# A change to a kernel

A Trainium2 kernel in raw Bass. Each change is traced through the code before it is run; then its result is given, and at the end why.

## The inputs

From the reference program:

~~~python
D_MODEL = 1024
BATCH = 1
SEQ = 512
DEPTH = 2
N_MIXERS = 2
N_CONV_LAYERS = (DEPTH + N_MIXERS - 1) // N_MIXERS
N_ATTN_LAYERS = DEPTH // N_MIXERS
NORM_EPS = 1e-6
CONV_WIDTH = 3
HEAD_DIM = 64
HEADS_PER_GROUP = D_MODEL // HEAD_DIM
DILATED_GROUPS = ((128, 1), (512, 4), (2048, 16))
N_ATTN_GROUPS = len(DILATED_GROUPS)
QKV_WIDTH = N_ATTN_GROUPS * 3 * HEADS_PER_GROUP * HEAD_DIM
ROPE_THETA = 10000.0
N_EXPERT_GROUPS = 4
EXPERTS_PER_GROUP = 4
N_EXPERTS = N_EXPERT_GROUPS * EXPERTS_PER_GROUP
FINE_TOP_K = 2
EXPERT_FF = D_MODEL // 2
kernel_name = "hybrid_shortconv_dilated_attn_hmoe"
_drawn_inputs = setup_inputs
def setup_inputs(seed: int = 0) -> dict:
    key = jax.random.key(seed)
    ks = jax.random.split(key, 20)
    f32 = jnp.float32
    nrm = lambda k, shape, s: jax.random.normal(k, shape, f32) * s
    d_s = D_MODEL ** -0.5
    return {
        "x": nrm(ks[0], (BATCH, SEQ, D_MODEL), 1.0),
        "positions": jnp.broadcast_to(jnp.arange(SEQ, dtype=jnp.int32), (BATCH, SEQ)),
        "norm_mix": 1.0 + nrm(ks[1], (DEPTH, D_MODEL), 0.05),
        "norm_ffn": 1.0 + nrm(ks[2], (DEPTH, D_MODEL), 0.05),
        "norm_final": 1.0 + nrm(ks[3], (D_MODEL,), 0.05),
        "conv_w_in": nrm(ks[4], (N_CONV_LAYERS, D_MODEL, 3 * D_MODEL), d_s),
        "conv_w": nrm(ks[5], (N_CONV_LAYERS, CONV_WIDTH, D_MODEL), CONV_WIDTH ** -0.5),
        "conv_w_out": nrm(ks[6], (N_CONV_LAYERS, D_MODEL, D_MODEL), d_s),
        "attn_w_qkv": nrm(ks[7], (N_ATTN_LAYERS, D_MODEL, QKV_WIDTH), d_s),
        "attn_w_o": nrm(ks[8], (N_ATTN_LAYERS, D_MODEL, D_MODEL), d_s),
        "w_coarse": nrm(ks[9], (DEPTH, D_MODEL, N_EXPERT_GROUPS), d_s),
        "b_coarse": nrm(ks[10], (DEPTH, N_EXPERT_GROUPS), 0.01),
        "w_fine": nrm(ks[11], (DEPTH, N_EXPERT_GROUPS, D_MODEL, EXPERTS_PER_GROUP), d_s),
        "b_fine": nrm(ks[12], (DEPTH, N_EXPERT_GROUPS, EXPERTS_PER_GROUP), 0.01),
        "w_gate": nrm(ks[13], (DEPTH, N_EXPERTS, D_MODEL, EXPERT_FF), d_s),
        "w_up": nrm(ks[14], (DEPTH, N_EXPERTS, D_MODEL, EXPERT_FF), d_s),
        "w_down": nrm(ks[15], (DEPTH, N_EXPERTS, EXPERT_FF, D_MODEL), EXPERT_FF ** -0.5),
    }
def setup_inputs(seed=0):
    import zlib
    import numpy as np
    out = dict(_drawn_inputs(seed))
    spreads = {}
    factors = {'b_coarse': 6.709, 'b_fine': 3.953}
    for name, (base, spread) in spreads.items():
        noise = np.random.default_rng([zlib.crc32(name.encode()), seed]).standard_normal(out[name].shape)
        drawn = base * np.exp(spread * noise) if base else spread * noise
        out[name] = __import__('jax').numpy.asarray(drawn.astype(out[name].dtype))
    for name, factor in factors.items():
        out[name] = (out[name] * factor).astype(out[name].dtype)
    return out
~~~

## The kernel

This version passes the check below. Parts that the changes do not touch are left out, as marked.

~~~python
from contextlib import ExitStack
import numpy as np
import concourse.bass as bass
from concourse import mybir
ALU = mybir.AluOpType
ACT = mybir.ActivationFunctionType
AX = mybir.AxisListType
F = mybir.dt.float32
FR = mybir.dt.float32r
BF = mybir.dt.bfloat16
I32 = mybir.dt.int32
P = 128
D = 1024
S = 512
NT = S // P
KD = D // P
FF = 512
KF = FF // P
NG, NPG = 4, 4
NE = NG * NPG
HD = 64
NATT = 3
KB = 1024
EPS = 1e-6
NEG = -1e30
CAND = NE * NT
MAX_ITEMS = NE + 2 * S // P
MIN_ITEMS = NE
ITEM_COLS = 32
KEYS = S + 2 * P
# ... lines 31 to 35 left out
def build(nc, x, positions, norm_mix, norm_ffn, norm_final, conv_w_in, conv_w, conv_w_out, attn_w_qkv,
# ... lines 37 to 52 left out
    with ExitStack() as ctx:
        base = -(-nc.sbuf_base // 64) * 64
        def at(name, shape, dt, off):
            return nc.alloc_sbuf_tensor_at(name, shape, dt, offset=base + int(off))
        A, B = 0, 16 * KB
        C = B + 32 * KB
        DR = C + 32 * KB
        E = DR + 24 * KB
        FG = E + int(72.25 * KB)
        G = FG + 16 * KB
# ... lines 63 to 65 left out
        xT_hi_all = at("xT_hi_all", [P, KD, S], FR, B)
        xT_lo_all = at("xT_lo_all", [P, KD, S], FR, B + 16 * KB)
# ... lines 68 to 85 left out
        hn = [at(f"hn{i}", [P, D], F, FG + 4 * KB * i) for i in range(2)]
        gain = at("gain", [P, D], F, FG + 8 * KB)
# ... lines 88 to 97 left out
        def temp(name, shape, dt=F):
            n = 4 * int(np.prod(shape[1:]))
            t = at(name, shape, dt, rt_off[0])
            rt_off[0] += -(-n // 32) * 32
            assert rt_off[0] <= E + int(56.25 * KB)
            return t
        g_off = [G]
        def keep(name, shape, dt=F):
            n = (2 if dt == BF else 4) * int(np.prod(shape[1:]))
            t = at(name, shape, dt, g_off[0])
# ... lines 108 to 125 stand in the diff
        rstd = keep("rstd", [P, NT])
        neghalf = keep("neghalf", [P, 1])
# ... lines 128 to 130 left out
        gates = keep("gates", [P, 2, NT])
# ... lines 132 to 134 left out
        dest_col = keep("dest_col", [P, 1], I32)
        items = keep("items", [1, ITEM_COLS + 2], I32)
# ... lines 137 to 143 stand in the diff
        def start_temp(name, shape, dt=F):
            t = at(name, shape, dt, s_off[0])
            s_off[0] += -(-4 * int(np.prod(shape[1:])) // 32) * 32
            return t
# ... lines 148 to 155 left out
        row_i = start_temp("row_i", [P, 1], I32)
        row_m = start_temp("row_m", [P, 1], I32)
# ... lines 158 to 190 stand in the diff
        ps = ctx.enter_context(nc.psum_tensor("ps", [P, 8, 512], F))
        def sem(name):
            return ctx.enter_context(nc.semaphore(name))
        gain_in = sem("gain_in")
        x_in = [sem(f"x_in{r}") for r in range(NT)]
        sp_passed, pool_passed, dve_passed = sem("sp_passed"), sem("pool_passed"), sem("dve_passed")
        pos_in, conv_in = sem("pos_in"), sem("conv_in")
        router_in = sem("router_in")
# ... lines 199 to 204 left out
        ssq_ready, rstd_ready, hn_ready, h_ready = sem("ssq_ready"), sem("rstd_ready"), sem("hn_ready"), sem("h_ready")
        x_turned, x_hi, x_lo = sem("x_turned"), sem("x_hi"), sem("x_lo")
# ... lines 207 to 211 left out
        hn_stored = [sem(f"hn_stored{i}") for i in range(2)]
        out_stored = [sem(f"out_stored{i}") for i in range(2)]
        rope_in, rope_added, qk_turned, qkT_ready, v_ready = (
            sem("rope_in"), sem("rope_added"), sem("qk_turned"), sem("qkT_ready"), sem("v_ready"))
        pads_cleared = sem("pads_cleared")
        q_padded, inverted, scaled = sem("q_padded"), sem("inverted"), sem("scaled")
        scored, masked, expd, p_turned, pt_a, pt_b, pv_done, o_stored = (
# ... lines 219 to 224 stand in the diff
            sem("pos_done"), sem("onehots"), sem("list_step"), sem("valid_ready"),
            sem("rank_done"), sem("item_oh_ready"), sem("items_done"))
        routed = sem("routed")
# ... lines 228 to 255 left out
        def _(sp):
# ... lines 257 to 276 left out
            def later_weights(l):
                with sp.Fori(0, NE - 2) as i:
                    gate_up(l, i + 1, 4, i)
# ... lines 280 to 286 stand in the diff
                    down(l, expert(i), 8, i)
# ... lines 288 to 296 left out
            def qkv_unit(j, rev, chunk):
                col = (chunk % NATT) * (3 * D) + (chunk // NATT) * 512 + (j % 6 // 2) * D
                dense(U_QKV + j, rev, w_qkv_v[:, 4 * (j % 2):4 * (j % 2) + 4, bass.ds(col, 512)])
# ... lines 300 to 309 stand in the diff
            for r in range(NT):
                sp.dma_start(h[:, r, :], x_v[:, r, :]).then_inc(x_in[r], 16)
                if r == 0:
# ... lines 313 to 323 stand in the diff
                dense(U_OUT + j, 0, w_out_v[:, 4 * (j % 2):4 * (j % 2) + 4, 512 * (j // 2):512 * (j // 2) + 512])
            def store_rows(first):
                for r in range(NT):
                    sp.wait_ge(hn_ready, first + r + 1)
# ... lines 328 to 364 left out
        def _(pool):
            steps = [0]
            def after(ins):
                steps[0] += 1
                ins.then_inc(pool_step, 1)
                pool.wait_ge(pool_step, steps[0])
            def rstd_tile(first, r):
                pool.wait_ge(ssq_ready, first + r + 1)
                after(pool.tensor_scalar(msq[:, r:r + 1], ssq[:, r:r + 1], 1.0 / D, EPS, ALU.mult, ALU.add))
                pool.tensor_tensor(rstd[:, r:r + 1], msq[:, r:r + 1], neghalf[:, :], ALU.pow).then_inc(rstd_ready, 1)
            def rstd_tiles(first):
                for r in range(NT):
                    rstd_tile(first, r)
            after(pool.memset(ident[:, :], 0.0))
            after(pool.affine_select(out=ident[:, :], in_=ident[:, :], compare_op=ALU.not_equal, fill=1.0, base=0,
                                     pattern=[[-1, P]], channel_multiplier=1))
            pool.memset(ones[:, :], 1.0)
# ... lines 382 to 394 stand in the diff
            pool.iota(dest_id[:, :, :], pattern=[[S, 2], [P, NT]], base=-2 * S, channel_multiplier=1, allow_small_or_imprecise_dtypes=True)
            pool.iota(cand_c[:, :], pattern=[[0, 1]], base=0, channel_multiplier=1, allow_small_or_imprecise_dtypes=True)
            pool.iota(row_i[:, :], pattern=[[0, 1]], base=0, channel_multiplier=1)
            pool.iota(dil0[:, :, :], pattern=[[0, 32], [1, 4]], base=0, channel_multiplier=0,
                      allow_small_or_imprecise_dtypes=True).then_inc(consts_ready, 1)
            rstd_tiles(0)
            after(pool.memset(mask[:, :, :], 0.0))
            for r in range(NT):
# ... lines 403 to 407 left out
                last = pool.affine_select(out=mask[:, r, S:S + P], in_=mask[:, r, S:S + P], compare_op=ALU.is_ge,
                                          fill=NEG, base=0, pattern=[[-1, P]], channel_multiplier=1)
            pool.wait_ge(rows_ready, 1)
            for r in range(NT):
                last = pool.affine_select(out=mask[:, r, S + P:KEYS], in_=dil[:, :, :].rearrange("p b q -> p (b q)"),
                                          compare_op=ALU.is_ge, fill=NEG, base=0, pattern=[[-1, P]],
                                          channel_multiplier=1)
# ... lines 415 to 421 stand in the diff
                for stored in hn_stored:
# ... lines 423 to 456 left out
            def rope_sum(g4):
                for r in range(NT):
                    pool.wait_ge(rope_in, g4 + r + 1)
# ... lines 460 to 466 stand in the diff
                with pool.Fori(0, NATT) as g:
# ... lines 468 to 471 left out
                pool.wait_ge(qkT_ready, s * 24 + 24 + 4)
# ... lines 473 to 479 stand in the diff
        def _(act):
# ... lines 481 to 484 left out
            def square(r, first, ready, count):
                act.wait_ge(ready, count)
                if first + r:
                    act.wait_ge(ssq_ready, first + r)
                act.activation(square_out[:, :], h[:, r, :], ACT.Square,
                               accum_out=ssq[:, r:r + 1]).then_inc(ssq_ready, 1)
            def turn_hi(stage, r):
                act.wait_ge(x_turned, 4 * min(stage, 3) + r + 1)
                act.activation(xT_hi_all[:, :, r * P:(r + 1) * P],
                               ps[:, 2 * r:2 * r + 2, :].rearrange("p a (k n) -> p (a k) n", n=P), ACT.Copy
                               ).then_inc(x_hi, 1)
            def squares_and_turn(stage, first, ready):
                for r in range(NT):
                    if r == NT - 1:
                        turn_hi(stage, 0)
                    square(r, first, *ready(r))
                for r in range(1, NT):
# ... lines 502 to 507 stand in the diff
                act.wait_ge(s["done"], rev * 6 + c + 1)
                act.activation(MW_hi[c % MSPLIT][:, :, :], m_raw[c % MRAW][:, :, :], ACT.Copy).then_inc(s["hi"], 1)
# ... lines 510 to 569 left out
            with act.Fori(0, 2) as c:
                for q in range(3):
                    hi(2 * q + 2, c)
                    for b in range(4):
# ... lines 574 to 576 left out
                        if q == 2:
                            act.wait_ge(gated, c * 4 + b + 1 + 4)
                            act.activation(mixT_hi[:, bass.ds(c * 4 + b, 1), :].rearrange("p a n -> p (a n)"),
                                           conv_o[:, b, :], ACT.Copy).then_inc(mix_hi, 1)
# ... lines 581 to 587 stand in the diff
            hi(U_QKV + 1)
# ... lines 589 to 636 left out
            for j in range(4):
                act.activation(xT_hi_all[:, 2 * j:2 * j + 2, :].rearrange("p a n -> p (a n)"), out_blocks(j), ACT.Copy
# ... lines 639 to 645 stand in the diff
                square(r, 16, h_ready, 12 + r + 1)
        @block.vector
        def _(dve):
            steps = [0]
            def after(ins):
                steps[0] += 1
                ins.then_inc(dve_step, 1)
                dve.wait_ge(dve_step, steps[0])
# ... lines 654 to 686 left out
            def turn_lo(stage, r):
                dve.wait_ge(x_hi, 4 * stage + r + 1)
                sl = slice(r * P, (r + 1) * P)
                dve.tensor_tensor(xT_lo_all[:, :, sl],
                                  ps[:, 2 * r:2 * r + 2, :].rearrange("p a (k n) -> p (a k) n", n=P),
                                  xT_hi_all[:, :, sl].bitcast(F), ALU.subtract).then_inc(x_lo, 1)
            def norm_and_turn(k, first, stage, made):
                for r in range(made, NT):
                    norm_row(k, first, r)
                    if r == NT - 1 and stage == 0:
                        lo(0)
                    if r >= 1:
# ... lines 699 to 799 stand in the diff
                dve.tensor_tensor(MW_lo[c % MSPLIT][:, :, :], m_raw[c % MRAW][:, :, :],
                                  MW_hi[c % MSPLIT][:, :, :].bitcast(F), ALU.subtract).then_inc(s["lo"], 1)
# ... lines 802 to 885 left out
            after(dve.tensor_scalar(row_m[:, :], row_i[:, :], 3, None, ALU.bitwise_and))
# ... lines 887 to 900 stand in the diff
                def link(ins, k):
                    ins.then_inc(dve_step, 1)
                    dve.wait_ge(dve_step, c * (4 * conv_chain) + (base_step + k + 1))
                for q in range(3):
# ... lines 905 to 929 left out
                    if q == 2:
                        for b in range(4):
# ... lines 932 to 934 left out
                            dve.tensor_tensor(dst, conv_o[:, b, :], src, ALU.subtract).then_inc(mix_lo, 1)
                    lo(2 * q + 3, c)
# ... lines 937 to 948 stand in the diff
            combine(0, 2, 8)
# ... lines 950 to 997 left out
            for j in range(4):
                dve.wait_ge(x_hi, 12 + j + 1)
                dve.tensor_tensor(xT_lo_all[:, 2 * j:2 * j + 2, :].rearrange("p a n -> p (a n)"), out_blocks(j),
                                  xT_hi_all[:, 2 * j:2 * j + 2, :].rearrange("p a n -> p (a n)").bitcast(F),
                                  ALU.subtract).then_inc(x_lo, 1)
            lo(54)
# ... lines 1004 to 1014 stand in the diff
        def _(pe):
            def turn_rows(first):
                for r in range(NT):
                    pe.wait_ge(hn_ready, first + r + 1)
                    for k in range(KD):
                        rows = hn[r % 2][:, k * P:(k + 1) * P]
                        ins = pe.transpose(ps[:, 2 * r + k // 4, (k % 4) * P:(k % 4 + 1) * P], rows, ident[:, :])
                    ins.then_inc(x_turned, 1)
            def project(u0, xh, xl, split, halves):
                for c in range(2):
                    for kh in range(2):
# ... lines 1026 to 1029 left out
                        for r in range(NT):
# ... lines 1031 to 1033 left out
                                              W_lo[u % 2][:, k, :], kh == 0 and k == 0, kh == 1 and k == 3)
                            if kh == 1 and r < NT - 1:
# ... lines 1036 to 1076 stand in the diff
                xl = xT_lo_all[:, 0:2, :].rearrange("p a (k n) -> p (a k) n", n=P)
# ... lines 1078 to 1142 left out
            with pe.Fori(0, 2) as c:
                for q in range(3):
                    for kh in range(2):
                        uc = 2 * q + kh
                        pe.wait_ge(split_lo, c * 6 + RAW + uc + 1)
                        for b in range(4):
# ... lines 1149 to 1155 left out
                            if kh == 1 and b < 3:
# ... lines 1157 to 1163 stand in the diff
            pe.sem_inc(v_ready, 4)
# ... lines 1165 to 1172 left out
            with pe.Fori(0, 2) as s:
# ... lines 1174 to 1231 left out
                for w in range(32):
# ... lines 1233 to 1239 left out
                    for n in range(6):
                        ins = pe.transpose(ps[:, 4 + n // 4, (n % 4) * P:(n % 4 + 1) * P],
                                           prob[w % 2][:, n * P:(n + 1) * P], ident[:, :])
# ... lines 1243 to 1249 stand in the diff
        "attn_w_o", "w_coarse", "b_coarse", "w_fine", "b_fine", "w_gate", "w_up", "w_down"]
# ... lines 1251 to 1263 left out
~~~

## The check

Each version is built for the chip and then run in the instruction-level simulator with its race detector on. The run must end, and the outputs must be finite and agree with the reference within bounds. A version can fail by a data race, a semaphore race, a deadlock, NaN or inf, wrong values, a read of memory that it has not written, or a refusal by the build. The simulator fills memory that was never written with NaN and refuses most reads of bytes that still belong to an earlier tile.

## Change 1, to the kernel above

~~~diff
--- before.py
+++ after.py
@@ -108,18 +108,24 @@
             g_off[0] += -(-n // 32) * 32
             return t
         ident = keep("ident", [P, P])
-        below = keep("below", [P, P])
+        ones_off = g_off[0]
         ones = keep("ones", [P, P])
         iota_f = keep("iota_f", [P, P])
         mask = keep("mask", [P, NT, KEYS], BF)
         cos_t = keep("cos_t", [P, NT, HD])
         sin_t = keep("sin_t", [P, NT, HD])
-        conv_rows = keep("conv_rows", [24, P])
         conv_c = keep("conv_c", [P, 24])
         wc_raw = keep("wc_raw", [P, KD, NG])
         wf_raw = keep("wf_raw", [P, NG, KD, NPG])
         wr2 = keep("wr2", [P, KD, 40], FR)
         wr = keep("wr", [P, KD, 20])
+        gain_p = keep("gain_p", [P, KD])
+        fold = keep("fold", [40, 20])
+        below_r = keep("below_r", [P, P], FR)
+        ones_r = at("ones_r", [P, P], FR, ones_off)
+        tie = keep("tie", [P, 16])
+        cand_at = keep("cand_at", [P, CAND])
+        earlier = keep("earlier", [CAND, CAND])
         bias_r = keep("bias_r", [P, 20])
         ssq = keep("ssq", [P, NT])
         msq = keep("msq", [P, NT])
@@ -137,7 +143,6 @@
         dest_id = keep("dest_id", [P, 2, NT])
         cand_j = keep("cand_j", [P, 1])
         cand_c = keep("cand_c", [P, 1])
-        rank4 = keep("rank4", [P, 4])
         exp512 = keep("exp512", [P, NE])
         assert base + g_off[0] <= nc.sbuf_usable_end, (base + g_off[0], nc.sbuf_usable_end)
         s_off = [E + int(56.25 * KB)]
@@ -158,33 +163,31 @@
         row_mf = start_temp("row_mf", [P, 1])
         dil = start_temp("dil", [P, 32, 4])
         dil0 = start_temp("dil0", [P, 32, 4])
-        lgT = at("lgT", [40, S], F, FG + 12 * KB)
+        below = start_temp("below", [P, P])
+        conv_rows = start_temp("conv_rows", [24, P])
+        cand_key = start_temp("cand_key", [P, CAND])
+        own_key = start_temp("own_key", [P, 1])
+        lgT = at("lgT", [40, S], F, E + int(48.25 * KB))
         lg = temp("lg", [P, NT, 20])
-        m1 = temp("m1", [P, NT])
-        m2 = temp("m2", [P, NT])
+        beats = at("beats", [P, NT * 5, 4, 4], F, FG + 8 * KB)
+        place = temp("place", [P, NT, 5, 4])
+        best = temp("best", [P, NT, 5])
         t4 = temp("t4", [P, NT, NG])
         oh_g = temp("oh_g", [P, NT, NG])
-        t16 = temp("t16", [P, NT, NG, NPG])
-        fsel = temp("fsel", [P, NT, NPG])
-        o1 = temp("o1", [P, NT, NPG])
-        o2 = temp("o2", [P, NT, NPG])
-        e1 = temp("e1", [P, NT, NG, NPG])
-        e2 = temp("e2", [P, NT, NG, NPG])
-        used = temp("used", [P, NT, NE])
+        e12 = temp("e12", [P, 2, NT, NE])
+        apart = temp("apart", [P, NT, NE])
+        used = temp("used", [P, NT, NE], FR)
+        slot_base = temp("slot_base", [P, NT, NE])
         row_count = temp("row_count", [P, NE])
-        row_counts = temp("row_counts", [P, NT, NE])
+        row_counts = temp("row_counts", [P, NE, NT], FR)
         ptop = temp("ptop", [P, NT])
         ex = temp("ex", [P, NT])
         rs = temp("rs", [P, NT])
-        slot_f = temp("slot_f", [P, 2, NT])
         slot_i = temp("slot_i", [P, 2, NT], I32)
         lane_i = temp("lane_i", [P, 2, NT], I32)
-        blk_i = temp("blk_i", [P, 2, NT], I32)
-        exp_i = temp("exp_i", [P, 2, NT], I32)
-        lane_f = temp("lane_f", [P, 2, NT])
         cand_f = temp("cand_f", [P, 2, NT])
-        lane_oh = [at(f"lane_oh{i}", [P, P], FR, FG + 14 * KB + 512 * i) for i in range(2)]
-        blk_oh = [temp(f"blk_oh{i}", [P, CAND], FR) for i in range(2)]
+        lane_oh = at("lane_oh", [P, 2, NT, P], FR, B + 28 * KB)
+        blk_oh = at("blk_oh", [P, 2, NT, CAND], FR, B + 26 * KB)
         valid = temp("valid", [P, 1])
         item_oh = temp("item_oh", [CAND, ITEM_COLS + 1])
         item_v = temp("item_v", [CAND, 1])
@@ -219,6 +222,7 @@
             sem("scored"), sem("masked"), sem("expd"), sem("p_turned"), sem("pt_a"), sem("pt_b"),
             sem("pv_done"), sem("o_stored"))
         logits_copied, logits_turned = sem("logits_copied"), sem("logits_turned")
+        row_scaled = sem("row_scaled")
         wr_ready, logits_done, ex_in, ex_out, used_ready = (
             sem("wr_ready"), sem("logits_done"), sem("ex_in"), sem("ex_out"), sem("used_ready"))
         pos_done, onehots, list_step, valid_ready, rank_done, item_oh_ready, items_done = (
@@ -280,7 +284,7 @@
                     down(l, i, 8, i)
                 sp.wait_ge(routed, 2 * l + 2)
                 def expert(i):
-                    return sp.value_load(items[0:1, bass.ds(i, 1)], min_val=0, max_val=CAND - 1) % NE
+                    return sp.value_load(items[0:1, bass.ds(i, 1)], min_val=0, max_val=CAND - 1) // NPG
                 later = later_items(sp)
                 with sp.Fori(NE - 2, later) as i:
                     gate_up(l, expert(i + 1), 4, i)
@@ -300,10 +304,12 @@
             def norm_gain(k):
                 sp.dma_start(gain[:, :], gains[k].to_broadcast([P, D])).then_inc(gain_in, 16)
             def router_weights(l):
-                sp.dma_start(wc_raw[:, :, :], w_coarse[l].rearrange("(p k) g -> p k g", k=KD)).then_inc(router_in, 16)
+                sp.dma_start(wc_raw[:, :, :], w_coarse[l].rearrange("(k p) g -> p k g", p=P)).then_inc(router_in, 16)
                 for g in range(NG):
-                    sp.dma_start(wf_raw[:, g, :, :], w_fine[l, g].rearrange("(p k) e -> p k e", k=KD)
+                    sp.dma_start(wf_raw[:, g, :, :], w_fine[l, g].rearrange("(k p) e -> p k e", p=P)
                                  ).then_inc(router_in, 16)
+                sp.dma_start(gain_p[:, :], norm_ffn[l].rearrange("(k p) -> p k", p=P),
+                             allow_slow_non_contiguous=True).then_inc(router_in, 16)
                 sp.dma_start(bias_r[:, 0:NG], b_coarse[l:l + 1, :].to_broadcast([P, NG])).then_inc(router_in, 16)
                 sp.dma_start(bias_r[:, NG:NG + NE], b_fine[l].rearrange("(o g) e -> o (g e)", o=1)
                              .to_broadcast([P, NE])).then_inc(router_in, 16)
@@ -313,11 +319,11 @@
                     norm_gain(0)
             sp.dma_start(pos_i[:, :], pos_v).then_inc(pos_in, 16)
             sp.dma_start(conv_rows[:, :], conv_w.rearrange("l t (j p) -> (l t j) p", p=P)).then_inc(conv_in, 16)
-            router_weights(0)
             with sp.Fori(0, 2) as c:
                 for q, col in enumerate((D, 2 * D, 0)):
                     for kh in range(2):
                         dense(2 * q + kh, c, w_in_v[:, 4 * kh:4 * kh + 4, bass.ds(c * 512 + col, 512)])
+            router_weights(0)
             sp.wait_ge(hn_ready, 4)
             norm_gain(1)
             for j in range(4):
@@ -382,13 +388,23 @@
             after(pool.memset(neghalf[:, :], -0.5))
             after(pool.affine_select(out=below[:, :], in_=ones[:, :], compare_op=ALU.is_gt, fill=0.0, base=0,
                                      pattern=[[1, P]], channel_multiplier=-1))
+            after(pool.tensor_copy(below_r[:, :], below[:, :]))
             inv = (np.float32(ROPE_THETA) ** (-np.arange(0, HD, 2, dtype=np.float32) / np.float32(HD))).astype(np.float32)
             for j in range(32):
                 last = pool.memset(inv_f[:, j:j + 1], float(inv[j]))
             last.then_inc(consts_ready, 1)
             pool.memset(u_pad[:, :, :, 0:1], 0.0)
-            for j in range(4):
-                pool.memset(rank4[:, j:j + 1], float(4 - j))
+            after(pool.memset(tie[:, :], 1.1754944e-38))
+            for j in range(1, 4):
+                pool.memset(tie[:, 4 * j:5 * j], 0.0)
+            after(pool.memset(fold[:, :], 0.0))
+            for j in range(2):
+                after(pool.affine_select(out=fold[:, :], in_=fold[:, :], compare_op=ALU.not_equal, fill=1.0,
+                                         base=-20 * j, pattern=[[-1, 20]], channel_multiplier=1))
+            pool.iota(cand_at[:, :], pattern=[[P, CAND]], base=0, channel_multiplier=0,
+                      allow_small_or_imprecise_dtypes=True)
+            pool.iota(cand_key[:, :], pattern=[[1, NE], [NE, NT]], base=0, channel_multiplier=0,
+                      allow_small_or_imprecise_dtypes=True)
             for e in range(NE):
                 pool.memset(exp512[:, e:e + 1], float(S * e))
             pool.iota(iota_f[:, :], pattern=[[1, P]], base=0, channel_multiplier=0, allow_small_or_imprecise_dtypes=True)
@@ -415,7 +431,7 @@
             last.then_inc(consts_ready, 1)
             def moe_rows(l):
                 s = M[l]
-                pool.wait_ge(x_lo, (8, 20)[l])
+                pool.wait_ge(logits_turned, 4 * l + 4)
                 pool.memset(x_rows[:, :], 0.0).then_inc(s["cleared"], 1)
                 pool.wait_ge(s["cleared"], 1)
                 pool.wait_ge(routed, 2 * l + 2)
@@ -460,7 +476,22 @@
                     pool.wait_ge(qk_turned, g4 + r + 1)
                     pool.tensor_tensor(qk_rot[:, r, :], rope_a[r % 2][:, :], rope_b[r % 2][:, :], ALU.add
                                        ).then_inc(rope_added, 1)
-            rstd_tiles(4)
+            def gain_row(first, r):
+                pool.wait_ge(row_scaled, first // 2 + r - 1)
+                row = hn[r % 2][:, :].rearrange("p (k q) -> p k q", k=KD)
+                pool.tensor_tensor(row, row, gain[:, :].rearrange("p (q k) -> p k q", k=KD), ALU.mult
+                                   ).then_inc(hn_ready, 1)
+            def router_rows(k, first):
+                pool.wait_ge(gain_in, 16 * (k + 1))
+                rstd_tile(first, 0)
+                rstd_tile(first, 1)
+                gain_row(first, 0)
+                rstd_tile(first, 2)
+                gain_row(first, 1)
+                rstd_tile(first, 3)
+                gain_row(first, 2)
+                gain_row(first, 3)
+            router_rows(1, 4)
             moe_rows(0)
             rstd_tiles(8)
             with pool.Fori(0, 2) as s:
@@ -473,7 +504,7 @@
                 pool.sem_inc(pool_passed, 1)
                 pool.memset(q_pad[0][HD:P, :, :], 0.0)
                 pool.memset(q_pad[1][0:HD, :, :], 0.0).then_inc(pads_cleared, 1)
-            rstd_tiles(12)
+            router_rows(3, 12)
             moe_rows(1)
             rstd_tiles(16)
         @block.scalar
@@ -502,6 +533,25 @@
                     if stage == 0 and r == 2:
                         hi(0)
                     turn_hi(stage, r)
+            def scale_row(l, r):
+                act.wait_ge(rstd_ready, 8 * l + 4 + r + 1)
+                if r >= 2:
+                    act.wait_ge(hn_stored[r % 2], 32 * l + 16)
+                act.activation(hn[r % 2][:, :].rearrange("p (k q) -> p k q", k=KD),
+                               h[:, r, :].rearrange("p (q k) -> p k q", k=KD), ACT.Copy, scale=rstd[:, r:r + 1]
+                               ).then_inc(row_scaled, 1)
+            def router_rows(l, stage):
+                first = 8 * l + 4
+                square(0, first, h_ready, 8 * l + 1)
+                square(1, first, h_ready, 8 * l + 2)
+                scale_row(l, 0)
+                square(2, first, h_ready, 8 * l + 3)
+                scale_row(l, 1)
+                for r in range(NT):
+                    turn_hi(stage, r)
+                square(3, first, h_ready, 8 * l + 4)
+                scale_row(l, 2)
+                scale_row(l, 3)
             def m_hi(l, c, rev):
                 s = M[l]
                 act.wait_ge(s["raw_in"][c % MRAW], rev * 16 + (c // MRAW + 1) * 16)
@@ -581,7 +631,7 @@
                     hi(2 * q + 3, c)
             hi(14)
             hi(15)
-            squares_and_turn(1, 4, lambda r: (h_ready, r + 1))
+            router_rows(0, 1)
             experts_begin(0)
             experts(0)
             hi(U_QKV)
@@ -639,7 +689,7 @@
                                ).then_inc(x_hi, 1)
             hi(54)
             hi(55)
-            squares_and_turn(4, 12, lambda r: (h_ready, 8 + r + 1))
+            router_rows(1, 4)
             experts_begin(1)
             experts(1)
             for r in range(NT):
@@ -699,101 +749,107 @@
                         turn_lo(stage, r - 1)
                 turn_lo(stage, NT - 1)
             def router_split(l):
-                dve.wait_ge(router_in, 16 * 7 * (l + 1))
-                dve.tensor_copy(wr[:, :, 0:NG], wc_raw[:, :, :])
-                after(dve.tensor_copy(wr[:, :, NG:20].rearrange("p k (g e) -> p k g e", g=NG),
-                                      wf_raw[:, :, :, :].rearrange("p g k e -> p k g e")))
+                dve.wait_ge(router_in, 16 * 8 * (l + 1))
+                dve.tensor_tensor(wr[:, :, 0:NG], wc_raw[:, :, :], gain_p[:, :].unsqueeze(2).to_broadcast([P, KD, NG]),
+                                  ALU.mult)
+                for g in range(NG):
+                    last = dve.tensor_tensor(wr[:, :, NG + NPG * g:NG + NPG * (g + 1)], wf_raw[:, g, :, :],
+                                             gain_p[:, :].unsqueeze(2).to_broadcast([P, KD, NPG]), ALU.mult)
+                after(last)
                 after(dve.tensor_copy(wr2[:, :, 0:20], wr[:, :, :]))
                 dve.tensor_tensor(wr2[:, :, 20:40], wr[:, :, :], wr2[:, :, 0:20].bitcast(F), ALU.subtract
                                   ).then_inc(wr_ready, 1)
             def bc(ap, n):
                 return ap.unsqueeze(len(ap.shape)).to_broadcast(list(ap.shape) + [n])
-            def first_max(o, vals, mx):
-                after(dve.tensor_reduce(mx[:, :], vals, AX.X, ALU.max))
-                after(dve.tensor_tensor(o, vals, bc(mx[:, :], 4), ALU.is_equal))
-                after(dve.tensor_tensor(o, o, rank4[:, :].unsqueeze(1).to_broadcast([P, NT, 4]), ALU.mult))
-                after(dve.tensor_reduce(rs[:, :], o, AX.X, ALU.max))
-                after(dve.tensor_tensor(o, o, bc(rs[:, :], 4), ALU.is_equal))
-            def route(l):
-                dve.wait_ge(logits_done, l + 1)
-                dve.tensor_copy(lgT[:, :], ps[0:40, 6, :]).then_inc(logits_copied, 1)
-                dve.wait_ge(logits_turned, l + 1)
-                parts = ps[:, 4, 0:40 * NT].rearrange("p (r n) -> p r n", r=NT)
-                after(dve.tensor_tensor(lg[:, :, :], parts[:, :, 20:40],
-                                        bias_r[:, :].unsqueeze(1).to_broadcast([P, NT, 20]), ALU.add))
-                after(dve.tensor_tensor(lg[:, :, :], parts[:, :, 0:20], lg[:, :, :], ALU.add))
-                coarse = lg[:, :, 0:NG]
-                first_max(oh_g[:, :, :], coarse, m1)
-                dve.tensor_tensor(t4[:, :, :], coarse, bc(m1[:, :], 4), ALU.subtract).then_inc(ex_in, 1)
-                after(dve.tensor_tensor(t16[:, :, :, :], lg[:, :, NG:20].rearrange("p r (g e) -> p r g e", g=NG),
-                                        bc(oh_g[:, :, :], NPG), ALU.mult))
-                after(dve.tensor_reduce(fsel[:, :, :], t16[:, :, :, :].rearrange("p r g e -> p r e g"), AX.X, ALU.add))
-                first_max(o1[:, :, :], fsel[:, :, :], m1)
-                after(dve.scalar_tensor_tensor(out=fsel[:, :, :], in0=o1[:, :, :], scalar=NEG, in1=fsel[:, :, :],
-                                               op0=ALU.mult, op1=ALU.add))
-                first_max(o2[:, :, :], fsel[:, :, :], m2)
-                dve.wait_ge(ex_out, 2 * l + 1)
-                dve.tensor_tensor(ex[:, :], m2[:, :], m1[:, :], ALU.subtract).then_inc(ex_in, 1)
-                after(dve.tensor_reduce(rs[:, :], t4[:, :, :], AX.X, ALU.add))
-                after(dve.reciprocal(ptop[:, :], rs[:, :]))
-                for o, ee in ((o1, e1), (o2, e2)):
-                    last = dve.tensor_tensor(ee[:, :, :, :], bc(oh_g[:, :, :], NPG),
-                                             o[:, :, :].unsqueeze(2).to_broadcast([P, NT, NG, NPG]), ALU.mult)
-                after(last)
-                dve.tensor_tensor(used[:, :, :], e1[:, :, :, :].rearrange("p r g e -> p r (g e)"),
-                                  e2[:, :, :, :].rearrange("p r g e -> p r (g e)"), ALU.add).then_inc(used_ready, 1)
+            def logits_copy(l, r):
+                dve.wait_ge(logits_done, 4 * l + r + 1)
+                dve.tensor_copy(lgT[:, r * P:(r + 1) * P], ps[0:40, 2 * r, 0:P]).then_inc(logits_copied, 1)
+            def logits_scale(l, r):
+                dve.wait_ge(rstd_ready, 8 * l + 4 + r + 1)
+                dve.wait_ge(logits_turned, 4 * l + r + 1)
+                return dve.scalar_tensor_tensor(out=lg[:, r, :], in0=ps[:, 2 * r + 1, 0:20],
+                                                scalar=rstd[:, r:r + 1], in1=bias_r[:, :], op0=ALU.mult, op1=ALU.add)
+            def route(l, stage):
+                for r in range(NT):
+                    turn_lo(stage, r)
+                for r in range(3):
+                    logits_copy(l, r)
+                logits_scale(l, 0)
+                logits_scale(l, 1)
+                logits_copy(l, 3)
+                logits_scale(l, 2)
+                after(logits_scale(l, 3))
+                fours = lg[:, :, :].rearrange("p r (g e) -> p (r g) e", e=4)
+                fine = lg[:, :, NG:20].rearrange("p r (g e) -> p r g e", g=NG)
+                places = place[:, :, :, :].rearrange("p r g e -> p (r g) e")
+                after(dve.tensor_tensor(beats[:, :, :, :], fours.unsqueeze(2).to_broadcast([P, NT * 5, 4, 4]),
+                                        bc(fours, 4), ALU.subtract))
+                after(dve.tensor_tensor(beats[:, :, :, :].rearrange("p n i j -> p n (i j)"),
+                                        beats[:, :, :, :].rearrange("p n i j -> p n (i j)"),
+                                        tie[:, :].unsqueeze(1).to_broadcast([P, NT * 5, 16]), ALU.is_ge))
+                after(dve.tensor_reduce(places, beats[:, :, :, :], AX.X, ALU.add))
+                after(dve.tensor_scalar(oh_g[:, :, :], place[:, :, 0, :], 0.0, None, ALU.is_equal))
+                def pick(o, level, op):
+                    return dve.scalar_tensor_tensor(out=o.rearrange("p r (g e) -> p r g e", g=NG), in0=place[:, :, 1:5, :],
+                                                    scalar=level, in1=bc(oh_g[:, :, :], NPG), op0=op, op1=ALU.mult)
+                pick(used[:, :, :], 2.0, ALU.is_lt).then_inc(used_ready, 1)
                 dve.wait_ge(used_ready, 2 * l + 1)
-                after(dve.tensor_reduce(row_count[:, :], used[:, :, :].rearrange("p r e -> p e r"), AX.X, ALU.add))
-                dve.tensor_copy(row_counts[:, :, :], row_count[:, :].unsqueeze(1).to_broadcast([P, NT, NE])
-                                ).then_inc(used_ready, 1)
-                dve.wait_ge(ex_out, 2 * l + 2)
-                after(dve.tensor_scalar(rs[:, :], ex[:, :], 1.0, None, ALU.add))
-                after(dve.reciprocal(rs[:, :], rs[:, :]))
-                after(dve.tensor_tensor(gates[:, 0, :], ptop[:, :], rs[:, :], ALU.mult))
-                after(dve.tensor_tensor(gates[:, 1, :], gates[:, 0, :], ex[:, :], ALU.mult))
+                after(dve.tensor_reduce(row_count[:, :], used[:, :, :].bitcast(F).rearrange("p r e -> p e r"), AX.X,
+                                        ALU.add))
+                dve.tensor_copy(row_counts[:, :, :], bc(row_count[:, :], NT)).then_inc(used_ready, 1)
+                pick(e12[:, 0], 0.0, ALU.is_equal)
+                after(pick(e12[:, 1], 1.0, ALU.is_equal))
+                after(dve.tensor_tensor(apart[:, :, :], e12[:, 1], e12[:, 0], ALU.subtract))
                 dve.wait_ge(pos_done, l + 1)
-                after(dve.tensor_tensor(used[:, :, :], ps[:, 5, 0:64].rearrange("p (r e) -> p r e", r=NT),
+                after(dve.tensor_tensor(slot_base[:, :, :], ps[:, 5, 0:64].rearrange("p (r e) -> p r e", r=NT),
                                         exp512[:, :].unsqueeze(1).to_broadcast([P, NT, NE]), ALU.add))
-                for c, ee in enumerate((e1, e2)):
-                    ev = ee[:, :, :, :].rearrange("p r g e -> p r (g e)")
-                    after(dve.tensor_tensor(ev, ev, used[:, :, :], ALU.mult))
-                    last = dve.tensor_reduce(slot_f[:, c, :], ev, AX.X, ALU.add)
-                after(last)
-                after(dve.tensor_copy(slot_i[:, :, :], slot_f[:, :, :]))
-                dve.tensor_scalar(lane_i[:, :, :], slot_i[:, :, :], P - 1, None, ALU.bitwise_and)
-                dve.tensor_scalar(exp_i[:, :, :], slot_i[:, :, :], 9, None, ALU.arith_shift_right)
-                after(dve.tensor_scalar(blk_i[:, :, :], slot_i[:, :, :], 7, NT - 1, ALU.arith_shift_right,
-                                        ALU.bitwise_and))
-                dve.tensor_copy(lane_f[:, :, :], lane_i[:, :, :])
-                dve.tensor_copy(slot_f[:, :, :], exp_i[:, :, :])
-                after(dve.tensor_copy(cand_f[:, :, :], blk_i[:, :, :]))
-                after(dve.scalar_tensor_tensor(out=cand_f[:, :, :], in0=cand_f[:, :, :], scalar=float(NE),
-                                               in1=slot_f[:, :, :], op0=ALU.mult, op1=ALU.add))
+                after(dve.tensor_tensor(e12[:, :, :, :], e12[:, :, :, :],
+                                        slot_base[:, :, :].unsqueeze(1).to_broadcast([P, 2, NT, NE]), ALU.mult))
+                after(dve.tensor_reduce(cand_f[:, :, :], e12[:, :, :, :], AX.X, ALU.add))
+                after(dve.tensor_copy(slot_i[:, :, :], cand_f[:, :, :]))
+                after(dve.tensor_scalar(lane_i[:, :, :], slot_i[:, :, :], P - 1, None, ALU.bitwise_and))
                 dve.tensor_scalar(valid[0:CAND, :], ps[0:CAND, 6, 0:1], cand_j[0:CAND, :], None, ALU.is_gt
                                   ).then_inc(valid_ready, 1)
-                for n in range(8):
-                    r, c = n // 2, n % 2
-                    if n == 4:
+                after(dve.tensor_tensor(cand_f[:, :, :], cand_f[:, :, :], lane_i[:, :, :], ALU.subtract))
+                for c in range(2):
+                    dve.tensor_tensor(lane_oh[:, c], iota_f[:, :].unsqueeze(1).to_broadcast([P, NT, P]),
+                                      bc(lane_i[:, c], P), ALU.is_equal)
+                    after(dve.tensor_tensor(blk_oh[:, c], cand_at[:, :].unsqueeze(1).to_broadcast([P, NT, CAND]),
+                                            bc(cand_f[:, c], CAND), ALU.is_equal))
+                    dve.tensor_tensor(blk_oh[:, c], blk_oh[:, c].bitcast(F), bc(dest_id[:, c], CAND), ALU.mult
+                                      ).then_inc(onehots, 1)
+                    if c == 0:
                         dve.wait_ge(rank_done, l + 1)
                         dve.wait_ge(valid_ready, l + 1)
                         after(dve.tensor_copy(item_v[:, :], ps[0:CAND, 7, 0:1]))
                         dve.tensor_scalar(item_oh[:, 0:ITEM_COLS], iota_f[0:CAND, 0:ITEM_COLS], item_v[:, :],
                                           valid[0:CAND, :], ALU.is_equal, ALU.mult).then_inc(item_oh_ready, 1)
-                    if n >= 2:
-                        dve.wait_ge(list_step, 8 * l + n - 1)
-                    dve.tensor_scalar(lane_oh[n % 2][:, :], iota_f[:, :], lane_f[:, c, r:r + 1], None, ALU.is_equal)
-                    dve.tensor_scalar(blk_oh[n % 2][:, :], iota_f[:, 0:CAND], cand_f[:, c, r:r + 1],
-                                      dest_id[:, c, r:r + 1], ALU.is_equal, ALU.mult).then_inc(onehots, 1)
                 dve.wait_ge(items_done, l + 1)
                 dve.tensor_scalar(items[:, ITEM_COLS:ITEM_COLS + 1], ps[0:1, 6, 64 + ITEM_COLS:65 + ITEM_COLS],
                                   -1.0, None, ALU.add)
                 dve.tensor_scalar(items[:, ITEM_COLS + 1:], ps[0:1, 6, 64 + ITEM_COLS:65 + ITEM_COLS],
                                   -2.0, None, ALU.add)
                 dve.tensor_copy(items[:, 0:ITEM_COLS], ps[0:1, 6, 64:64 + ITEM_COLS]).then_inc(routed, 1)
-                dve.wait_ge(list_step, 8 * l + 8)
+                dve.wait_ge(list_step, l + 1)
                 after(dve.tensor_scalar(dest_list[:, :], ps[:, 5, 128:128 + CAND], float(2 * S), None, ALU.add))
                 dve.tensor_scalar(tok_list[:, :], dest_list[:, :], 2 * S + S - 1, None, ALU.bitwise_and
                                   ).then_inc(routed, 1)
+                after(dve.tensor_reduce(best[:, :, :].rearrange("p r g -> p (r g)"), fours, AX.X, ALU.max))
+                dve.tensor_tensor(t4[:, :, :], lg[:, :, 0:NG], bc(best[:, :, 0], 4), ALU.subtract).then_inc(ex_in, 1)
+                after(dve.tensor_tensor(apart[:, :, :].rearrange("p r (g e) -> p r g e", g=NG),
+                                        apart[:, :, :].rearrange("p r (g e) -> p r g e", g=NG), fine, ALU.mult))
+                dve.tensor_reduce(ex[:, :], apart[:, :, :], AX.X, ALU.add).then_inc(ex_in, 1)
+                m_lo(l, 0, 0)
+                m_lo(l, 1, 0)
+                m_lo(l, 2, 0)
+                dve.wait_ge(ex_out, 2 * l + 1)
+                after(dve.tensor_reduce(rs[:, :], t4[:, :, :], AX.X, ALU.add))
+                after(dve.reciprocal(ptop[:, :], rs[:, :]))
+                dve.wait_ge(ex_out, 2 * l + 2)
+                after(dve.tensor_scalar(rs[:, :], ex[:, :], 1.0, None, ALU.add))
+                after(dve.reciprocal(rs[:, :], rs[:, :]))
+                after(dve.tensor_tensor(gates[:, 0, :], ptop[:, :], rs[:, :], ALU.mult))
+                after(dve.tensor_tensor(gates[:, 1, :], gates[:, 0, :], ex[:, :], ALU.mult))
             def m_lo(l, c, rev):
                 s = M[l]
                 dve.wait_ge(s["hi"], rev * 6 + c + 1)
@@ -887,14 +943,16 @@
             after(dve.tensor_copy(row_mf[:, :], row_m[:, :]))
             after(dve.tensor_scalar(dil0[:, :, :], dil0[:, :, :], row_mf[:, :], None, ALU.is_equal))
             dve.tensor_scalar(dil[:, :, :], dil0[:, :, :], -NEG, NEG, ALU.mult, ALU.add).then_inc(rows_ready, 1)
-            after(dve.tensor_scalar(row_m[:, :], row_i[:, :], 4, None, ALU.arith_shift_right))
+            dve.tensor_scalar(cand_j[:, :], row_mf[:, :], float(P), -0.5, ALU.mult, ALU.add)
+            after(dve.tensor_scalar(row_m[:, :], row_i[:, :], 2, None, ALU.arith_shift_right))
+            after(dve.tensor_scalar(own_key[:, :], row_mf[:, :], float(NE), None, ALU.mult))
             after(dve.tensor_copy(row_mf[:, :], row_m[:, :]))
-            dve.tensor_scalar(cand_j[:, :], row_mf[:, :], float(P), -0.5, ALU.mult, ALU.add)
+            after(dve.tensor_tensor(own_key[:, :], own_key[:, :], row_mf[:, :], ALU.add))
+            after(dve.tensor_scalar(earlier[:, :], cand_key[0:CAND, :], own_key[0:CAND, :], None, ALU.is_gt))
             dve.wait_ge(trig_done, 1)
             for half, sign in ((0, -1.0), (32, 1.0)):
                 dve.tensor_copy(cos_t[:, :, half:half + 32], trig[:, 1])
                 after(dve.tensor_scalar(sin_t[:, :, half:half + 32], trig[:, 0], sign, None, ALU.mult))
-            router_split(0)
             base_step = steps[0]
             conv_chain = 5
             with dve.Fori(0, 2) as c:
@@ -937,12 +995,9 @@
             steps[0] = base_step + 2 * 4 * conv_chain
             lo(14)
             lo(15)
+            router_split(0)
             residual_add(0, U_OUT)
-            norm_and_turn(1, 4, 1, 0)
-            for c in range(2):
-                m_lo(0, c, 0)
-            route(0)
-            m_lo(0, 2, 0)
+            route(0, 1)
             experts(0)
             lo(U_QKV)
             lo(U_QKV + 1)
@@ -1004,11 +1059,7 @@
             lo(55)
             dve.wait_ge(h_back, 16)
             residual_add(1, U_O)
-            norm_and_turn(3, 12, 4, 0)
-            for c in range(2):
-                m_lo(1, c, 0)
-            route(1)
-            m_lo(1, 2, 0)
+            route(1, 4)
             experts(1)
             combine(1, 4, 16)
         @block.tensor
@@ -1036,41 +1087,57 @@
                                 ins.then_inc(proj_done, 1)
                         ins.then_inc(unit_done, 1)
             def router(l):
+                for r in range(NT):
+                    pe.wait_ge(h_ready, 8 * l + r + 1)
+                    for k in range(KD):
+                        ins = pe.transpose(ps[:, 2 * r + k // 4, (k % 4) * P:(k % 4 + 1) * P],
+                                           h[:, r, k * P:(k + 1) * P], ident[:, :])
+                    ins.then_inc(x_turned, 1)
                 pe.wait_ge(wr_ready, l + 1)
-                pe.wait_ge(x_lo, (4 if l == 0 else 16) + 4)
-                for k in range(KD):
-                    for n, xt in enumerate((xT_hi_all, xT_lo_all)):
-                        ins = pe.matmul(ps[0:40, 6, :], wr2[:, k, :], xt[:, k, :], start=(k == 0 and n == 0),
-                                        stop=(k == KD - 1 and n == 1))
-                ins.then_inc(logits_done, 1)
-                pe.wait_ge(logits_copied, l + 1)
-                for r in range(NT):
-                    ins = pe.transpose(ps[:, 4, 40 * r:40 * r + 40], lgT[:, r * P:(r + 1) * P], ident[0:40, 0:40])
-                ins.then_inc(logits_turned, 1)
+                def logits(r):
+                    pe.wait_ge(x_lo, (4 if l == 0 else 16) + r + 1)
+                    for k in range(KD):
+                        for n, xt in enumerate((xT_hi_all, xT_lo_all)):
+                            ins = pe.matmul(ps[0:40, 2 * r, 0:P], wr2[:, k, :], xt[:, k, r * P:(r + 1) * P],
+                                            start=(k == 0 and n == 0), stop=(k == KD - 1 and n == 1))
+                    ins.then_inc(logits_done, 1)
+                def turn_logits(r):
+                    pe.wait_ge(logits_copied, 4 * l + r + 1)
+                    pe.matmul(ps[:, 2 * r + 1, 0:20], lgT[:, r * P:(r + 1) * P], fold[:, :], start=True, stop=True
+                              ).then_inc(logits_turned, 1)
+                logits(0)
+                logits(1)
+                logits(2)
+                turn_logits(0)
+                turn_logits(1)
+                logits(3)
+                turn_logits(2)
+                turn_logits(3)
                 pe.wait_ge(used_ready, 2 * l + 1)
-                pe.matmul(ps[:, 5, 0:NT * NE], below[:, :], used[:, :, :].rearrange("p r e -> p (r e)"), start=True,
+                pe.matmul(ps[:, 5, 0:NT * NE], below_r[:, :], used[:, :, :].rearrange("p r e -> p (r e)"), start=True,
                           stop=False)
                 for q in range(NT - 1):
-                    pe.matmul(ps[:, 5, NE * (q + 1):NT * NE], ones[:, :],
+                    pe.matmul(ps[:, 5, NE * (q + 1):NT * NE], ones_r[:, :],
                               used[:, q, :].unsqueeze(1).to_broadcast([P, NT - 1 - q, NE]), start=False,
                               stop=(q == NT - 2))
                 pe.wait_ge(used_ready, 2 * l + 2)
-                pe.matmul(ps[0:CAND, 6, 0:1], row_counts[:, :, :].rearrange("p j e -> p (j e)"), ones[:, 0:1],
+                pe.matmul(ps[0:CAND, 6, 0:2], row_counts[:, :, :].rearrange("p e j -> p (e j)"), ones_r[:, 0:2],
                           start=True, stop=True).then_inc(pos_done, 1)
                 pe.wait_ge(valid_ready, l + 1)
-                pe.matmul(ps[0:CAND, 7, 0:1], below[0:CAND, 0:CAND], valid[0:CAND, :], start=True, stop=True
+                pe.matmul(ps[0:CAND, 7, 0:1], earlier[:, :], valid[0:CAND, :], start=True, stop=True
                           ).then_inc(rank_done, 1)
-                for n in range(8):
-                    if n == 4:
+                for c in range(2):
+                    pe.wait_ge(onehots, 2 * l + c + 1)
+                    for r in range(NT):
+                        ins = pe.matmul(ps[:, 5, 128:128 + CAND], lane_oh[:, c, r, :], blk_oh[:, c, r, :],
+                                        start=(c + r == 0), stop=(c == 1 and r == NT - 1))
+                    if c == 0:
                         pe.wait_ge(item_oh_ready, l + 1)
                         pe.matmul(ps[0:1, 6, 64:64 + ITEM_COLS], cand_c[0:CAND, :], item_oh[:, 0:ITEM_COLS],
                                   start=True, stop=True)
                         pe.matmul(ps[0:1, 6, 64 + ITEM_COLS:65 + ITEM_COLS], valid[0:CAND, :], ones[0:CAND, 0:1],
                                   start=True, stop=True).then_inc(items_done, 1)
-                    pe.wait_ge(onehots, 8 * l + n + 1)
-                    ins = pe.matmul(ps[:, 5, 128:128 + CAND], lane_oh[n % 2][:, :], blk_oh[n % 2][:, :],
-                                    start=(n == 0), stop=(n == 7))
-                    ins.then_inc(list_step, 1)
+                ins.then_inc(list_step, 1)
             def experts(l):
                 s = M[l]
                 xh = xT_hi_all[:, 0:2, :].rearrange("p a (k n) -> p (a k) n", n=P)
@@ -1157,7 +1224,6 @@
                                 ins.then_inc(block_done, 1)
                         ins.then_inc(unit_done, 1)
             project(U_OUT, mixT_hi, mixT_lo, mix_lo, (5, 8))
-            turn_rows(4)
             router(0)
             experts(0)
             turn_rows(8)
@@ -1243,7 +1309,6 @@
                     ins.then_inc(p_turned, 1)
                 weighted(31)
             project(U_O, xT_hi_all, xT_lo_all, x_lo, (14, 16))
-            turn_rows(12)
             router(1)
             experts(1)
 _INS = ["x", "positions", "norm_mix", "norm_ffn", "norm_final", "conv_w_in", "conv_w", "conv_w_out", "attn_w_qkv",
~~~

### Trace

1. The diff, in order.
- Keeps: `below` and `conv_rows` move to start temps. New keeps are `gain_p`, `fold`, `below_r`, `tie`, `cand_at` and `earlier`. `ones_r` is an FR tensor at `ones_off`. `rank4` goes.
- Temps: `lgT` moves to E+48.25 KB, `beats` sits at FG+8 KB, `lane_oh` at B+28 KB and `blk_oh` at B+26 KB. `used` and `row_counts` become FR.
- Semaphore `row_scaled` is new. The expert index becomes `// NPG`.
- SP: router weights use the `(k p)` layout, an eighth router DMA loads `gain_p`, and the layer 0 load moves after the conv weights.
- Pool: new constants; `moe_rows` waits on `logits_turned`; `router_rows` and `gain_row` are new.
- ACT: `scale_row` and `router_rows` replace `squares_and_turn` at two places.
- DVE: router split with gain, per-row logits, new `route`; `norm_and_turn` is removed at two places.
- PE: transposes of raw `h`, per-row logits in bank 2r, folds in bank 2r+1, list matmuls in two groups.

2. `ones_r` covers the bytes of `ones`, which `pool.memset(ones[:, :], 1.0)` writes before constants are announced. `below_r` is written by `after(pool.tensor_copy(below_r...))`. The value 1.0 is exact in any reduced format. Both operands of the `used` matmul are FR, and the count matmul has width 2 on both `ones_r[:, 0:2]` and its output.

3. Are the `tie` slices right? For j=1, 2, 3 they are 4:5, 8:10 and 12:15. With entry (i, j) at 4i+j these are the pairs j<i, so an equal earlier logit beats a later one. Elsewhere the threshold is tiny but positive, so an equal or self comparison fails. The winner has place 0 and the second has place 1. This agrees with `pick`.

4. Candidate numbering. A slot is 512e + position; removing `lane_i` leaves a multiple of 128 equal to 128(4e+block). `cand_at` holds 128c for c=0..63. `cand_j` uses p&3 as block, and `row_counts` is laid out `(e j)`. Expert = candidate // 4. `own_key` is 16(p&3)+(p>>2), and `cand_key` at column 4e+j is e+16j. `earlier[k,m]` is 1 where key(m) > key(k), so the rank counts earlier candidates. The numbering is consistent.

5. Router semaphores. DMAs per layer: one coarse, four fine, one gain, two bias, which is 8, matching `16 * 8 * (l + 1)`. `row_scaled`: for first=4 the wait is 2+r-1 = r+1; for first=12 it is 6+r-1 = r+5. ACT posts four per layer, so both agree. `logits_done`, `logits_copied` and `logits_turned` each rise by four a layer, and the waits are 4l+r+1.

6. PSUM. `logits(0)` writes bank 0 after x_lo reaches 5, so ACT and DVE have finished reading banks 0 and 1 for that row. `logits_copy` reads bank 0 while PE moves to banks 2 and 4. The fold for row 0 writes bank 1, read only after `logits_turned`. Bank 5 is next written by the `used` matmul after `used_ready`, which follows the logits reads. No collision appears here. Which banks `project` fills stands in omitted lines.

7. Does a deadlock arise between ACT and Pool? ACT runs square 0, square 1, `scale_row(l, 0)`, square 2, `scale_row(l, 1)`, the four turns, square 3, then rows 2 and 3. Pool runs rstd 0, rstd 1, gain 0, rstd 2, gain 1, rstd 3, gain 2, gain 3. rstd 3 needs only square 3, and gain 2 needs only `scale_row(l, 2)`. That one needs `hn_stored[0]` at 32l+16, a store that follows gain 0. There is no cycle.

8. Who else uses `beats` bytes? `beats` is 20·4·4 floats, 1280 bytes, at FG+8 KB. `gain = at("gain", [P, D], F, FG + 8 * KB)` starts at the same byte and spans 4096 bytes. So `beats` lies on the first 320 gain values. The last readers of this gain are Pool's four `gain_row` calls, each reading `gain[:, :]` whole.

9. What orders the DVE write of `beats` behind those reads? In layer 0 the DVE passes these waits:
- `turn_lo`: x_hi, ACT's turns.
- `logits_copy`: `logits_done`, from PE.
- `logits_scale`: `rstd_ready` at 4+r+1 and `logits_turned` at r+1.
For r=3 the strongest Pool wait is rstd_ready ≥ 8, posted by `rstd_tile(first, 3)`. Pool then still has `gain_row(first, 2)` and `gain_row(first, 3)` to run. The rstd wait therefore covers rows 0 and 1 at most.

10. Could the PE chain carry the order? PE's `router` waits on `h_ready`, `wr_ready`, `x_lo` and `logits_copied`; none derives from the `hn_ready` increments of `gain_row`. The old `turn_rows(4)` waited on `hn_ready` and is removed. The old `norm_and_turn` ran the normalisation on DVE itself; it is removed too. ACT's turns come before `scale_row(l, 2)`, so x_hi carries nothing either.

11. Timing. After rstd 3, the DVE needs one 20-element op and then writes `beats`. Pool's row 2 multiply covers 1024 elements with two inputs, and row 3 must also wait until row 1 of `hn` has been stored by DMA. Row 3's gain read thus falls well after the `beats` write. Besides the race, rows 2 and 3 of `hn` would take difference or 0/1 values as gain.

12. Remaining places. `lane_oh` and `blk_oh` lie over `xT_lo_all` k=5..7, whose last matmul reads precede `logits_turned`. `ex_in` is posted before the three `m_lo` calls, so ACT's exps do not depend on them. The placement of `x_rows` and the temp start stand in omitted lines.

13. Weighing: the overlap of `beats` with `gain` in layer 0 has no ordering in the printed waits, and the reads and write nearly coincide on any schedule. Wrong values would follow, but the race detector should report the unordered access first. The forecast is a data race between the DVE write of `beats` and Pool's read of `gain`.

Verdict before the run: it fails with a data race (chance of passing: 6 in 100).

### Result

The version read memory that it had not written, or went out of bounds.

~~~text
RuntimeError: Attempt to read data for sbuf tensor ones_r_115 (id: 72) accessed memory that's potentially conflicting with
  - ones_102 (line 56, 
~~~

## Trying a fix

The message names `ones_r_115` as the tensor being read and `ones_102` as the one whose bytes it meets; "line 56" belongs to `ones_102`, and the rest is cut. `ones_r` is placed at `ones_off`, the start of `ones`. Only `pool.memset(ones[:, :], 1.0)` fills those 512 bytes; nothing writes through `ones_r`. The first `ones_r[:, :]` matmul therefore reads bytes that belong to another tensor. The added line `ones_r = at(...)` set this off, and step 2 accepted it. A repair needs separate bytes written as FR. A new keep costs 512 bytes of a total that is not printed. The later `lane_oh` bytes cost nothing: their xT_lo reads precede `logits_turned`, and `lane_oh` is written after `pos_done`. `beats` over `gain`, found in steps 8 to 11, is another unsafe overlay and moves there too.

~~~diff
--- before.py
+++ after.py
@@ -109,5 +109,4 @@
             return t
         ident = keep("ident", [P, P])
-        ones_off = g_off[0]
         ones = keep("ones", [P, P])
         iota_f = keep("iota_f", [P, P])
@@ -123,5 +122,4 @@
         fold = keep("fold", [40, 20])
         below_r = keep("below_r", [P, P], FR)
-        ones_r = at("ones_r", [P, P], FR, ones_off)
         tie = keep("tie", [P, 16])
         cand_at = keep("cand_at", [P, CAND])
@@ -170,5 +168,6 @@
         lgT = at("lgT", [40, S], F, E + int(48.25 * KB))
         lg = temp("lg", [P, NT, 20])
-        beats = at("beats", [P, NT * 5, 4, 4], F, FG + 8 * KB)
+        beats = at("beats", [P, NT * 5, 4, 4], F, B + 28 * KB)
+        ones_r = at("ones_r", [P, P], FR, B + 30 * KB)
         place = temp("place", [P, NT, 5, 4])
         best = temp("best", [P, NT, 5])
@@ -780,4 +779,5 @@
                 logits_scale(l, 2)
                 after(logits_scale(l, 3))
+                after(dve.tensor_copy(ones_r[:, :], ones[:, :]))
                 fours = lg[:, :, :].rearrange("p r (g e) -> p (r g) e", e=4)
                 fine = lg[:, :, NG:20].rearrange("p r (g e) -> p r g e", g=NG)
~~~

DVE writes `ones_r` after the last `logits_turned` wait and before `used_ready`, on which PE waits; `pos_done` follows PE's last read of it, in both layers. `beats` takes 1280 bytes from B+28 KB and `ones_r` 512 from B+30 KB, so they are disjoint, and the `after` wait on the DVE's last read of `beats` frees it before `lane_oh`. No total grows. The risks are a left-out user of that region, such as `x_rows`, and another fault that the early stop hid. Chance of passing: 62 in 100.

The patched version passed the check.

The run confirms that the two moves and the added copy pass together; the patched version was not run on a chip. The added copy ends the refused read and gives PE the same 1.0 values as before, so for that fault the patch only quiets the check. "A repair needs separate bytes written as FR" is too strong: one FR allocation with a `bitcast(F)` view, written as FR, would also do. The price is one awaited DVE copy per layer. No run tested the `beats` move alone, so the race rests on the printed waits and on no run.

## Why change 1 failed

The deciding rule is taken from the message and the stated check: most reads through one tensor are refused while the bytes belong to an overlapping tensor that wrote them. Before the change, PE read `ones` under the name that wrote it.

For this fault only the checker objects. The Trainium skill's page on SBUF describes an operand as a start address and step/count pairs, without a tensor name, and the same 1.0 words stand there. Chip not run.

The trace in hindsight. Step 2 went wrong: it took bytes written under one name as written under another. Searching the diff for a writer of `ones_r` finds none.

Steps 8 to 10 hold on recount. No run reported that race. The patched version takes `beats` off `gain`, to B+28 KB.

Step 11 states that row 3's gain read falls "well after the `beats` write" and that wrong gains follow; no timing shows this. Step 13 says instead that the reads and the write "nearly coincide on any schedule", which no timing shows either, and expects the race report first, although the `ones_r` read needs no timing at all to fail.

To carry over. When a change adds a second tensor at an existing offset to read bytes that another tensor wrote, whether or not the dtype differs, look for a write under the new name before its first read, or for one allocation with a `bitcast` view.
